# A change to a kernel

A Trainium2 kernel in raw Bass for eight cores. Each change is traced through the code before it is run; then its result is given, and at the end why.

## The inputs

From the reference program:

~~~python
D_MODEL = 1024
BATCH = 8
SEQ = 2048
DEPTH = 1
D_CONV = 1024
CONV_W = 3
N_HEADS = 16
HEAD_DIM = 64
N_KV = 4
GROUP = N_HEADS // N_KV
D_ATT = N_HEADS * HEAD_DIM
D_KV = N_KV * HEAD_DIM
CMP_LEN = 32
CMP_STRIDE = 16
CMP_HID = 128
SLC_LEN = 64
N_SEL = 8
WINDOW = 512
Q_BLOCK = 64
N_MIXERS = 2
NORM_EPS = 1e-6
SPLITS = (D_CONV, D_CONV, D_CONV, D_CONV,
          D_ATT,
          D_KV, D_KV, D_KV, D_KV, D_KV, D_KV,
          3 * N_HEADS,
          D_ATT,
          N_MIXERS * D_MODEL)
N_IN = 4 * D_CONV + 2 * D_ATT + 6 * D_KV + 3 * N_HEADS + N_MIXERS * D_MODEL
def setup_inputs(seed: int = 0) -> dict:
    key = jax.random.key(seed)
    ks = jax.random.split(key, 16)
    nrm = lambda k, shape, scale: jax.random.normal(k, shape, jnp.float32) * scale
    return {
        "x": nrm(ks[0], (BATCH, SEQ, D_MODEL), 1.0),
        "norm_w": 1.0 + nrm(ks[1], (DEPTH, D_MODEL), 0.02),
        "w_in": nrm(ks[2], (DEPTH, D_MODEL, N_IN), D_MODEL ** -0.5),
        "conv_w": nrm(ks[3], (DEPTH, CONV_W, D_CONV), CONV_W ** -0.5),
        "conv_b": nrm(ks[4], (DEPTH, D_CONV), 0.02),
        "cmp_pe_k": nrm(ks[5], (DEPTH, CMP_LEN, HEAD_DIM), 0.1),
        "cmp_pe_v": nrm(ks[6], (DEPTH, CMP_LEN, HEAD_DIM), 0.1),
        "cmp_w1_k": nrm(ks[7], (DEPTH, CMP_LEN * HEAD_DIM, CMP_HID), (CMP_LEN * HEAD_DIM) ** -0.5),
        "cmp_w2_k": nrm(ks[8], (DEPTH, CMP_HID, HEAD_DIM), CMP_HID ** -0.5),
        "cmp_w1_v": nrm(ks[9], (DEPTH, CMP_LEN * HEAD_DIM, CMP_HID), (CMP_LEN * HEAD_DIM) ** -0.5),
        "cmp_w2_v": nrm(ks[10], (DEPTH, CMP_HID, HEAD_DIM), CMP_HID ** -0.5),
        "w_proj_a": nrm(ks[11], (DEPTH, D_CONV, D_MODEL), D_CONV ** -0.5),
        "w_proj_b": nrm(ks[12], (DEPTH, D_ATT, D_MODEL), D_ATT ** -0.5),
        "w_out": nrm(ks[13], (DEPTH, D_MODEL, D_MODEL), D_MODEL ** -0.5),
        "final_norm_w": 1.0 + nrm(ks[14], (D_MODEL,), 0.02),
    }
~~~

## The kernel

This version passes the check below. Parts that the changes do not touch are left out, as marked.

~~~python
from collections import namedtuple
import ml_dtypes
import numpy as np
import concourse.bass as bass
import concourse.mybir as mybir
from concourse.bass_utils import run_bass_kernel_spmd
F32 = mybir.dt.float32
BF16 = mybir.dt.bfloat16
AF = mybir.ActivationFunctionType
ALU = mybir.AluOpType
D = 1024
T = 2048
NH = 16
NG = 4
HD = 64
N_IN = 9776
NEG = -30000.0
EPS = 1e-6
O_HA, O_B, O_C, O_ZA, O_Q = 0, 1024, 2048, 3072, 4096
O_KC, O_VC, O_KS, O_VS, O_KW, O_VW = 5120, 5376, 5632, 5888, 6144, 6400
O_GN, O_ZB, O_GM = 6656, 6704, 7728
NCMP = 127
def _bf16r(x):
    u = np.ascontiguousarray(x, dtype=np.float32).view(np.uint32).astype(np.uint64)
    r = ((u + 0x7FFF + ((u >> 16) & 1)) >> 16) << 16
    return (r & 0xFFFFFFFF).astype(np.uint32).view(np.float32)
def _consts():
# ... lines 28 to 32 left out
    tt = np.arange(T)
    key = np.arange(T)
    alk = np.stack([np.ones(T), np.ones(T), 64.0 * (key // 64), 64.0 * (key // 64), key % 64, key % 64, 64.0 * (key // 64), key % 64]).astype(np.float32)
    E = NEG * (key[None, :] // 64 == np.arange(32)[:, None]).astype(np.float32)
# ... lines 37 to 40 left out
    blk = np.arange(NCMP)[None, :]
    row = np.arange(32)[:, None]
    kc = np.stack([np.concatenate([alc, np.zeros((24, NCMP)), NEG * (blk == 32 * tg - 1 + row)], 0) for tg in range(4)], 1)
    c["kaug_c"] = np.tile(kc[:, :, None, :], (1, 1, NG, 1)).reshape(64, 4, NG * NCMP).astype(np.float32)
# ... lines 45 to 64 left out
    c["vcc"] = np.tile(vcc[:, None, :], (1, NG, 1))
# ... lines 66 to 68 left out
    F = np.where(forced, 100.0, np.where(j <= cur, 0.0, -100.0)).astype(np.float32)
    c["fimp"] = np.ascontiguousarray(F.reshape(16, 128, 32).transpose(1, 0, 2))
    return {n: np.ascontiguousarray(a).astype(ml_dtypes.bfloat16) for n, a in c.items()}
_CONST_SHAPES = {"ident": [128, 128], "tri": [128, 2, 128], "kaug_s": [64, T], "kaug_w": [32, T],
                 "kaug_c": [64, 4, NG * NCMP], "stair": [32, T], "qal": [8, NH, T], "vcc": [NCMP, NG, 33],
                 "fimp": [128, 16, 32]}
_IN_SHAPES = {"x": [T, D], "w_in": [D, N_IN], "nw_b": [128, D], "conv_wT": [128, 8, 3], "conv_bT": [128, 8],
              "peT_k": [64, 64], "peT_v": [64, 64], "w1k": [2048, 128], "w1v": [2048, 128],
              "w2k": [128, 64], "w2v": [128, 64], "wpa": [D, D], "wpb": [D, D], "wo": [D, D], "fnw_b": [128, D]}
NX = 10
Step = namedtuple("Step", "n kind G g tg hl pieces width first last unit c w")
Piece = namedtuple("Piece", "kt r lo hi off")
Job = namedtuple("Job", "k seg kind a b i n slot")
CONV_UNITS = [0, 2, 2, 3, 0, 2, 2, 3, 0, 2, 2, 3, 1, 3, 3, 4]
O_CONV = {"h": O_HA, "c": O_C, "a": O_ZA, "b": O_B}
CONV_KINDS = "hcab"
def _plan_steps():
    segs, n, unit, c, w = {}, 0, 0, 0, 0
    def add(seg, kind, G, hl, banks):
        nonlocal n, unit, c, w
        tg = G % 4
# ... lines 90 to 106 left out
        tg = G % 4
# ... lines 108 to 115 left out
def _parts(kind):
    return 4 if kind == "n" else 8
# ... lines 118 to 124 left out
        g, tg = G // 4, G % 4
# ... lines 126 to 164 left out
SEGS = _plan_steps()
STEPS = [s for seg in sorted(SEGS) for s in SEGS[seg]]
N_STEPS = len(STEPS)
JOBS, QUOTA = _plan_jobs(SEGS)
FRONT = [j for j in JOBS if j.seg < 0]
DENSE = [j for j in JOBS if j.seg >= 0]
JOB = {(j.kind, j.a, j.b): j for j in JOBS}
SEG_END = {seg: SEGS[seg][-1].n + 1 for seg in SEGS}
def build_nc():
    nc = bass.Bass("TRN2", target_bir_lowering=False)
    dr = {}
    for n, s in list(_IN_SHAPES.items()) + list(_CONST_SHAPES.items()):
        dr[n] = nc.dram_tensor(n, s, BF16 if n in _CONST_SHAPES else F32, kind="ExternalInput").ap()
    out_d = nc.dram_tensor("out", [T, D], F32, kind="ExternalOutput").ap()
    a_d = nc.dram_tensor("scr_a", [8, 128, T], BF16, kind="Internal").ap().rearrange("k p t -> p k t")
    b_d = nc.dram_tensor("scr_b", [8, 128, T], BF16, kind="Internal").ap().rearrange("k p t -> p k t")
# ... lines 181 to 184 left out
    PS = [nc.alloc_psum_tensor("psb%d" % i, [128, 512], F32) for i in range(8)]
    psbf = lambda i: PS[i][:, :].bitcast(BF16)
    total = 212000 // 32 * 32
    arena = nc.alloc_sbuf_tensor("s_arena", [128, total // 4], F32)
    base = nc.sbuf_base - total
    place = {"at": 0, "end": total}
    def ar(n, shp, dt):
        size = -(-int(np.prod(shp[1:])) * (4 if dt == F32 else 2) // 32) * 32
        t = nc.alloc_sbuf_tensor_at("s_" + n, shp, dt, offset=base + place["at"])
        place["at"] += size
        assert place["at"] <= place["end"], (n, place["at"], place["end"])
        return t
    hT = ar("hT", [128, 8, T], BF16)
    ident = ar("ident", [128, 128], BF16)
# ... lines 199 to 201 left out
    at_KS = place["at"]
# ... lines 203 to 205 left out
    Q = ar("Q", [128, 4, T], BF16)
    at_V = place["at"]
    V2s = [ar("V2%d" % i, [128, 16, 2, 65], BF16) for i in range(2)]
    wa = [ar("wa%d" % i, [128, 8, 256], BF16) for i in range(4)]
    at_wc = place["at"]
    wc = [ar("wc%d" % i, [128, 8, 128], BF16) for i in range(8)]
    at_u = place["at"]
# ... lines 213 to 216 left out
    KC = ar("KC", [128, 4, NG * NCMP], BF16)
    VC = ar("VC", [NCMP, NG, 97], BF16)
# ... lines 219 to 233 left out
    at_M2 = place["at"]
# ... lines 235 to 240 left out
    obts = [ar("obt%d" % i, [128, 256], BF16) for i in range(4)]
    at_M2_end = place["at"]
# ... lines 243 to 260 left out
    xns = [nc.alloc_sbuf_tensor_at("s_xn%d" % i, [128, D], BF16, offset=base + at_u + 2048 * i) for i in range(4)]
    def wslot(n, off, shp):
        return nc.alloc_sbuf_tensor_at("s_" + n, shp, BF16, offset=base + off)
    at_wa = at_V + 2 * 4160
    tail_at = [at_wa + 2 * 4096, at_wa + 3 * 4096, at_KS, at_KS + 2 * 4096, at_V, at_wa, at_wa + 4096,
               at_wc, at_wc + 4096, at_wc + 2 * 4096, at_wc + 3 * 4096, at_u, at_u + 4096,
               at_KS + 4096, at_KS + 3 * 4096, at_V + 4160]
    wt = [wslot("wt%d" % i, off, [128, 8, 256]) for i, off in enumerate(tail_at)]
    wos = [wslot("wo%d" % i, at_Q + 8192 * i, [128, 8, 512]) for i in range(2)]
    place["at"], place["end"] = at_M1, at_M1_end
    mix0 = ar("mix0", [128, 8, 512], BF16)
    sgs = [[ar("sg%d" % (2 * p + i), [128, 512], F32) for i in range(2)] for p in range(2)]
    ms = [ar("m%d" % i, [128, 512], F32) for i in range(2)]
    xr = [ar("xr%d" % i, [128, D], F32) for i in range(2)]
    fnw = ar("fnw", [128, D], F32)
    place["at"], place["end"] = at_M2, at_M2_end
    mix1 = ar("mix1", [128, 8, 512], BF16)
    a1 = ar("ta1", [128, 8, 512], BF16)
    b1 = ar("tb1", [128, 8, 512], BF16)
    xr.append(ar("xr2", [128, D], F32))
    os_ = [ar("os%d" % i, [128, D], F32) for i in range(2)]
    junk2 = ar("junk2", [128, D], BF16)
    tas, tbs, mixs = [a0, a1], [b0, b1], [mix0, mix1]
    sem = nc.alloc_semaphore
    l_id, l_cst, l_kcvc, l_aug, l_cw1, l_gn, l_nw, l_fnw = [sem("ld_" + n) for n in ("ident", "cst", "kcvc", "kaug", "w1", "wgn", "nw", "fnw")]
    l_x = [sem("ld_x%d" % i) for i in range(NX)]
# ... lines 287 to 289 left out
    l_wt = [sem("ld_wt%d" % i) for i in range(16)]
    l_wo = sem("ld_wo")
    l_a = [sem("ld_a%d" % i) for i in range(2)]
    l_b = [sem("ld_b%d" % i) for i in range(2)]
    l_xr = [sem("ld_xr%d" % i) for i in range(3)]
    t_a = [sem("st_a%d" % i) for i in range(3)]
# ... lines 296 to 300 left out
    s_job = sem("dense_mm")
    s_kce, s_kco, s_q, s_k, s_v = [sem(n) for n in ("kcvc_even", "kcvc_odd", "Q", "KSKW", "V2")]
    s_zt, s_zs, s_nq, s_oT = [sem(n) for n in ("z_tanh", "zsil", "Qsel", "obT")]
    s_has, s_u, s_y0, s_y1, s_y2, s_st, s_sz, s_yb, s_oa = [sem(n) for n in ("has", "u", "y_tap2", "y_tap1", "y_tap0", "sz_tanh", "sz", "y_gate", "out_a")]
    s_pb, s_pbe, s_cm, s_hid, s_c2, s_kcv = [sem(n) for n in ("pebias_mm", "pebias", "cmp_mm", "cmp_hid", "cmp2_mm", "KCVC")]
    s_S, s_exp, s_pv, s_O = [sem(n) for n in ("scores", "exp", "pv", "O_unit")]
    s_oc, s_r1, s_r2, s_ci, s_im = [sem(n) for n in ("O_cmp", "csum", "crecip", "cimp", "impacc")]
    s_impm, s_top, s_sel = [sem(n) for n in ("impm", "top8", "negw")]
    s_cf1, s_cf2, s_cf3 = sem("osum"), sem("orecip"), sem("ocoef")
    s_pr, s_o1, s_o2, s_ob = [sem(n) for n in ("prod", "o_add1", "o_add2", "obt")]
    s_pt, s_sg0, s_sg1, s_m, s_mb, s_mix = [sem(n) for n in ("tail_mm", "sig0", "sig1", "mix_a", "mix_b", "mixT")]
    s_po, s_xadd, s_fs, s_fq, s_fr, s_fo = [sem(n) for n in ("out_mm", "resid", "fmeansq", "frms", "frrms", "fout")]
# ... lines 313 to 316 left out
    def wa_loads(i):
        return sum(4 if wa_blocks[m][0] == "KV" else 1 for m in range(i % 4, i + 1, 4))
    def wa_last_job(i):
        name = wa_blocks[i]
        if name == "KC":
            return JOB["kc", 1, 3]
        if name == "VC":
            return JOB["kc", 3, 3]
        kind, g = name
        return {"Q": JOB["Q", 4 * g + 3, 1], "KV": JOB["V", g, 3]}.get(kind) or JOB["z", 4 * g + 3, 1]
    def tcols(tg):
        return slice(tg * 512, (tg + 1) * 512)
    def read_out(j):
        return {"kc": (s_kce, 2 * j.i + 2), "Q": (s_q, 2 * j.i + 2), "K": (s_k, 2 * j.i + 2),
                "V": (s_v, j.i + 1), "z": (s_zs, j.i + 1), "n": (s_nq, 4 * j.i + 4), "o": (s_oT, j.i + 1),
                "h": (s_has, j.i + 1), "c": (s_u, j.i + 1), "a": (s_sz, j.i + 1), "b": (s_yb, j.i + 1)}[j.kind]
    def pe_transpose_x(tt):
        tensor.wait_ge(s_xn, tt + 1)
        if tt >= 2:
            tensor.wait_ge(s_hT, tt - 1)
        pv = psbf(tt % 2)
        for k in range(8):
            mm = tensor.transpose(pv[:, k * 128:(k + 1) * 128], xns[tt % 4][:, k * 128:(k + 1) * 128], ident[:, :])
        mm.then_inc(s_xT, 1)
# ... lines 341 to 413 left out
        for tt in range(4):
            pe_transpose_x(tt)
        dense = pe_dense(FRONT, 4)
        for tg in range(4):
# ... lines 418 to 425 left out
    def pe_gates():
        tensor.wait_ge(l_gn, 16)
        for tt in range(16):
            for k in range(8):
                mm = tensor.matmul(PS[6 + tt // 8][:, (tt % 8) * 48:(tt % 8 + 1) * 48], hT[:, k, tt * 128:(tt + 1) * 128],
                                   wgn[:, k, :], start=(k == 0), stop=(k == 7))
            mm.then_inc(s_gn, 1)
# ... lines 433 to 443 left out
        def second(e):
            tensor.wait_ge(s_hid, e + 1)
            if e >= 2:
                tensor.wait_ge(s_kcv, e - 1)
            if e % 2 == 0:
                tensor.matmul(PS[2][0:64, 0:NCMP], w2k[:, :], hids[0][:, 0:NCMP], start=True, stop=True).then_inc(s_c2, 1)
            else:
                tensor.matmul(PS[3][0:NCMP, 0:64], hids[1][:, 0:NCMP], w2v[:, :], start=True, stop=True).then_inc(s_c2, 1)
# ... lines 452 to 481 left out
    def pe_pv(s):
        tensor.wait_ge(s_exp, s.n + 1)
        P, acc = Pbs[s.n % 4], PS[3 + s.unit % 3]
        if s.first and s.unit >= 3:
            old = [o for o in STEPS if o.unit == s.unit - 3 and o.last][0]
            if old.kind == "c":
                tensor.wait_ge(s_ci, old.c + 1)
            else:
                tensor.wait_ge(s_O, old.w + 1)
        if s.kind == "c":
            m = 32 * s.tg + 31
            for i in range(4):
                mm = tensor.matmul(acc[:, i * 97:(i + 1) * 97], P[0:m, i * 128:(i + 1) * 128], VC[0:m, s.g, :], start=True, stop=True)
        else:
            vb = 0 if s.kind == "s" else 1
            for p in s.pieces:
                for i in range(p.lo, p.hi + 1):
                    at = p.off + 128 * (i - p.lo)
                    mm = tensor.matmul(acc[:, i * 65:(i + 1) * 65], P[:, at:at + 128], V2s[s.g % 2][:, p.kt, vb, :],
                                       start=(s.first and p.off == 0 and i == p.lo), stop=(s.last and i == p.hi), skip_group_check=True)
        mm.then_inc(s_pv, 1)
    def pe_attention():
        tensor.wait_ge(s_kcv, 8)
# ... lines 505 to 508 left out
        tensor.wait_ge(s_pbe, 2)
        tensor.wait_ge(s_q, 12)
        tensor.wait_ge(l_q[0], 16 * 2)
        dense = pe_dense(DENSE, 2)
        for s in STEPS:
            if s.G < 15 and s.kind == "w" and s.first and s.hl == 0:
                tensor.wait_ge(l_q[(s.G + 1) % 4], 16 * 2 * ((s.G + 1) // 4 + 1))
# ... lines 516 to 523 left out
                pe_pv(STEPS[s.n - 2])
        pe_pv(STEPS[-2])
        pe_pv(STEPS[-1])
    def pe_out(tt, banks):
        tensor.wait_ge(s_mix, 8 * (tt // 4 + 1))
        if tt == 0:
            tensor.wait_ge(l_wo, 16 * 2)
        if 1 <= tt <= 12:
            tensor.wait_ge(s_xadd, 2 * tt)
        for hf in range(2):
            for k in range(8):
                mm = tensor.matmul(PS[banks[hf]][:, :], mixs[(tt // 4) % 2][:, k, (tt % 4) * 128:(tt % 4 + 1) * 128], wos[hf][:, k, :],
                                   start=(k == 0), stop=(k == 7))
        mm.then_inc(s_po, 1)
    def pe_tail():
        tensor.wait_ge(s_exp, N_STEPS)
        tensor.wait_ge(s_O, 128)
        for j in DENSE[-2:]:
            tensor.wait_ge(*read_out(j))
        it = 0
        for tg in range(4):
            for c in range(8):
                for q, (blk, evac) in enumerate(((0, s_sg0), (2, s_m), (1, s_sg1), (3, s_mb))):
                    m = 4 * it + q
                    if m >= 6:
                        tensor.wait_ge((s_sg0, s_m, s_sg1, s_mb)[(m - 6) % 4], (m - 6) // 4 + 1)
                    if tg == 0 and c % 2 == 0:
                        tensor.wait_ge(l_wt[4 * (c // 2) + blk], 16)
                    if c == 0 and q == 1:
                        tensor.wait_ge(l_a[tg % 2], 16 * (tg // 2 + 1))
                    if c == 0 and q == 3:
                        tensor.wait_ge(l_b[tg % 2], 16 * (tg // 2 + 1))
                    for k in range(8):
                        src = (hT[:, k, tcols(tg)], tas[tg % 2][:, k, :], hT[:, k, tcols(tg)], tbs[tg % 2][:, k, :])[q]
                        mm = tensor.matmul(PS[m % 6][:, :], wt[4 * (c // 2) + blk][:, k, (c % 2) * 128:(c % 2 + 1) * 128], src,
                                           start=(k == 0), stop=(k == 7))
                    mm.then_inc(s_pt, 1)
                it += 1
                if tg == 0 and c == 3:
                    tensor.wait_ge(s_oT, 15)
                    for i in range(4):
                        tensor.wait_ge(s_ob, 60 + i + 1)
                        for cc in range(2):
                            mm = tensor.transpose(psbf(6)[:, cc * 512 + i * 128:cc * 512 + (i + 1) * 128],
                                                  obts[i][:, cc * 128:(cc + 1) * 128], ident[:, :])
                    mm.then_inc(s_job, 1)
                    tensor.wait_ge(s_oT, 16)
                if tg and c % 2 == 1:
                    pe_out(4 * (tg - 1) + c // 2, (6, 7))
        tensor.wait_ge(s_mix, 32)
        for i, banks in enumerate(((6, 7), (0, 1), (2, 3), (4, 5))):
            pe_out(12 + i, banks)
    def act_square(tt):
        scalar.wait_ge(l_x[tt % NX], 16 * (tt // NX + 1))
        scalar.activation(junk[:, :], xts[tt % NX][:, :], AF.Square, scale=1.0 / 32, accum_out=stat[:, tt:tt + 1]).then_inc(s_ms, 1)
        scalar.wait_ge(s_ms, tt + 1)
        scalar.activation(stat[:, 16 + tt:17 + tt], stat[:, tt:tt + 1], AF.Sqrt, bias=EPS).then_inc(s_rt, 1)
    def act_hT(tt):
        scalar.wait_ge(s_xT, tt + 1)
        scalar.copy(hT[:, :, tt * 128:(tt + 1) * 128], psbf(tt % 2).rearrange("p (k t) -> p k t", k=8)).then_inc(s_hT, 1)
        if tt + 3 < 16:
            act_square(tt + 3)
    def act_job(j):
        if j.kind in ("K", "V", "n", "o", "c", "b"):
            return
        scalar.wait_ge(s_job, j.k + 1)
        if j.kind == "kc":
            dst = (kcTs, vcTs)[j.a // 2][2 * (j.a % 2) + 1]
# ... lines 592 to 609 left out
    def act_front():
        for tt in range(3):
            act_square(tt)
        for tt in range(4):
            act_hT(tt)
        for tg in range(4):
            for q in range(4):
                act_job(FRONT[4 * tg + q])
                if tg < 3:
                    act_hT(4 * tg + 4 + q)
        for j in FRONT[16:]:
            act_job(j)
    def act_gates():
        for hf in range(2):
            scalar.wait_ge(s_gn, 8 * hf + 8)
            scalar.activation(gates[:, 8 * hf:8 * hf + 8, :], PS[6 + hf][:, 0:384].rearrange("p (t c) -> p t c", t=8),
                              AF.Sigmoid).then_inc(s_gat, 1)
    def act_compress():
        for which in range(2):
            scalar.wait_ge(s_pb, which + 1)
            scalar.copy(stat[:, 48 + which:49 + which], PS[4 + which][:, 0:1]).then_inc(s_pbe, 1)
        scalar.wait_ge(s_pbe, 2)
        for e in range(8):
            scalar.wait_ge(s_cm, e + 1)
            if e >= 2:
                scalar.wait_ge(s_c2, e - 1)
            scalar.activation(hids[e % 2][:, 0:NCMP], PS[e % 2][:, 0:NCMP], AF.Silu, bias=stat[:, 48 + e % 2:49 + e % 2]).then_inc(s_hid, 1)
        act_gates()
# ... lines 638 to 652 left out
    def act_tail():
        scalar.wait_ge(s_oa, 32)
        scalar.wait_ge(s_zs, 32)
        def mean_square(tt):
            scalar.wait_ge(s_xadd, 2 * tt + 2)
            scalar.activation(junk2[:, :], xr[tt % 3][:, :], AF.Square, scale=1.0 / 32, accum_out=stat[:, 50 + tt:51 + tt]).then_inc(s_fs, 1)
            scalar.wait_ge(s_fs, tt + 1)
            scalar.activation(stat[:, 70 + tt:71 + tt], stat[:, 50 + tt:51 + tt], AF.Sqrt, bias=EPS).then_inc(s_fq, 1)
        it = 0
        for tg in range(4):
            for c in range(8):
                p = it % 2
                scalar.wait_ge(s_pt, 4 * it + 1)
                if it >= 2:
                    scalar.wait_ge(s_mix, it - 1)
                scalar.activation(sgs[p][0][:, :], PS[(4 * it) % 6][:, :], AF.Sigmoid).then_inc(s_sg0, 1)
                scalar.wait_ge(s_pt, 4 * it + 3)
                scalar.activation(sgs[p][1][:, :], PS[(4 * it + 2) % 6][:, :], AF.Sigmoid).then_inc(s_sg1, 1)
                it += 1
                if tg and c % 2 == 0 and (tg > 1 or c):
                    mean_square(4 * (tg - 1) + c // 2 - 1)
        for tt in range(11, 16):
            mean_square(tt)
    def dve_xn(tt):
        vector.wait_ge(s_rt, tt + 1)
        vector.reciprocal(stat[:, 32 + tt:33 + tt], stat[:, 16 + tt:17 + tt]).then_inc(s_rs, 1)
        vector.wait_ge(s_rs, tt + 1)
        if tt >= 4:
            vector.wait_ge(s_xT, tt - 3)
        vector.scalar_tensor_tensor(out=xns[tt % 4][:, :], in0=xts[tt % NX][:, :], scalar=stat[:, 32 + tt:33 + tt],
                                    in1=nwb[:, :], op0=ALU.mult, op1=ALU.mult).then_inc(s_xn, 1)
    def dve_job(j):
        if j.kind == "Q":
            return
        if j.kind == "z":
            vector.wait_ge(s_zt, j.i + 1)
            if j.a >= 2:
                vector.wait_ge(s_ob, 4 * (j.a - 1))
            vector.scalar_tensor_tensor(out=zsil[j.a % 2][:, 2 * j.b:2 * j.b + 2, :], in0=zth[j.i % 2].rearrange("p (i c) -> p i c", i=2),
                                        scalar=1.0, in1=PS[j.slot][:, :].rearrange("p (i c) -> p i c", i=2),
                                        op0=ALU.add, op1=ALU.mult).then_inc(s_zs, 1)
            return
        if j.kind == "h":
            return
        if j.kind == "a":
            vector.wait_ge(s_st, j.i + 1)
            vector.scalar_tensor_tensor(out=sz[j.i % 2][:, :], in0=sz[j.i % 2][:, :], scalar=1.0, in1=PS[j.slot][:, :],
                                        op0=ALU.add, op1=ALU.mult).then_inc(s_sz, 1)
            return
        vector.wait_ge(s_job, j.k + 1)
        if j.kind == "kc":
            dst = (kcTs, vcTs)[j.a // 2][2 * (j.a % 2)]
            for e in range(2):
                vector.tensor_copy(dst[64 * e:64 * e + 64, :, 32 * j.b:32 * j.b + 32, :].rearrange("d a c b -> d c a b"),
                                   PS[j.slot][0:64, :].rearrange("d (c a b e) -> d c a b e", a=4, b=2, e=2)[:, :, :, :, e]).then_inc(s_kce, 1)
        elif j.kind == "K":
            vector.tensor_copy(KSs[j.a % 2][0:64, tcols(j.b)], PS[j.slot][0:64, :]).then_inc(s_k, 1)
            vector.tensor_copy(KWs[j.a % 2][0:64, tcols(j.b)], PS[j.slot][64:128, :]).then_inc(s_k, 1)
        elif j.kind == "V":
            vector.tensor_copy(V2s[j.a % 2][:, 4 * j.b:4 * j.b + 4, :, 0:64],
                               PS[j.slot][:, :].rearrange("p (i b d) -> p i b d", i=4, b=2)).then_inc(s_v, 1)
        elif j.kind == "n":
            for hl in range(4):
                vector.tensor_copy(Q[96:128, hl, tcols(j.a % 4)], psbf(j.slot)[0:32, 0:512]).then_inc(s_nq, 1)
        elif j.kind == "o":
            dve_obt(j.a, j.slot)
        elif j.kind == "c":
            o, ct, p = 2 + j.b * 512, j.a, j.i % 2
            vector.wait_ge(s_has, j.i + 1)
            vector.tensor_tensor(u[:, o:o + 512], PS[j.slot][:, :], has[p][:, :], op=ALU.mult).then_inc(s_u, 1)
            vector.wait_ge(s_u, j.i + 1)
            if j.i >= 2:
                vector.wait_ge(s_oa, j.i - 1)
            vector.tensor_scalar(y[p][:, :], u[:, o:o + 512], cwT[:, ct, 2:3], cbT[:, ct:ct + 1], op0=ALU.mult, op1=ALU.add).then_inc(s_y0, 1)
            vector.wait_ge(s_y0, j.i + 1)
            vector.scalar_tensor_tensor(out=y[p][:, :], in0=u[:, o - 1:o + 511], scalar=cwT[:, ct, 1:2], in1=y[p][:, :],
                                        op0=ALU.mult, op1=ALU.add).then_inc(s_y1, 1)
            vector.wait_ge(s_y1, j.i + 1)
            vector.scalar_tensor_tensor(out=y[p][:, :], in0=u[:, o - 2:o + 510], scalar=cwT[:, ct, 0:1], in1=y[p][:, :],
                                        op0=ALU.mult, op1=ALU.add).then_inc(s_y2, 1)
        elif j.kind == "b":
            p = j.i % 2
            vector.wait_ge(s_y2, j.i + 1)
            vector.tensor_tensor(y[p][:, :], PS[j.slot][:, :], y[p][:, :], op=ALU.mult).then_inc(s_yb, 1)
            vector.wait_ge(s_yb, j.i + 1)
            vector.wait_ge(s_sz, j.i + 1)
            if j.i >= 3:
                vector.wait_ge(t_a[j.i % 3], 16 * (j.i // 3))
            vector.tensor_tensor(oas[j.i % 3][:, :], y[p][:, :], sz[p][:, :], op=ALU.mult).then_inc(s_oa, 1)
    def dve_obt(G, slot):
        if G >= 2:
            vector.wait_ge(t_b[G % 2], 16 * (G // 2))
        vector.tensor_copy(obs[G % 2][:, :, :], psbf(slot).rearrange("p (j t) -> p j t", j=2)).then_inc(s_oT, 1)
# ... lines 746 to 749 left out
        for tt in range(4):
            dve_xn(tt + 2)
        for tg in range(4):
# ... lines 753 to 758 left out
    def dve_compress():
        vector.wait_ge(l_kcvc, 16 * 2)
        for g in range(NG):
            vector.wait_ge(s_c2, 2 * g + 1)
            vector.tensor_copy(KC[0:64, :, g * NCMP:(g + 1) * NCMP],
                               PS[2][0:64, 0:NCMP].unsqueeze(1).to_broadcast([64, 4, NCMP])).then_inc(s_kcv, 1)
            vector.wait_ge(s_c2, 2 * g + 2)
            vector.tensor_copy(VC[:, g, 0:64], PS[3][0:NCMP, 0:64]).then_inc(s_kcv, 1)
# ... lines 767 to 812 left out
    def dve_attention():
        vector.wait_ge(l_cst, 16 * 4)
        vector.tensor_scalar(cwT[:, :, :], cwT[:, :, :], 0.5, None, op0=ALU.mult).then_inc(s_cw, 1)
        vector.tensor_scalar(cbT[:, :], cbT[:, :], 0.5, None, op0=ALU.mult).then_inc(s_cw, 1)
        vector.wait_ge(s_gat, 2)
        vector.tensor_scalar(gates[:, :, :], gates[:, :, :], 0.5, None, op0=ALU.mult).then_inc(s_cw, 1)
        vector.wait_ge(s_cw, 3)
        vector.memset(u[:, 0:2], 0.0).then_inc(s_cw, 1)
# ... lines 821 to 831 left out
        for j in DENSE[pos:]:
            dve_job(j)
    def dve_residual(tt):
        banks = (6, 7) if tt < 13 else (2 * (tt - 13), 2 * (tt - 13) + 1)
        vector.wait_ge(s_po, tt + 1)
        vector.wait_ge(l_xr[tt % 3], 16 * (tt // 3 + 1))
        for hf in range(2):
            cols = slice(hf * 512, (hf + 1) * 512)
            vector.tensor_tensor(xr[tt % 3][:, cols], PS[banks[hf]][:, :], xr[tt % 3][:, cols], op=ALU.add).then_inc(s_xadd, 1)
    def dve_final(tt):
        vector.wait_ge(s_fq, tt + 1)
        vector.reciprocal(stat[:, 90 + tt:91 + tt], stat[:, 70 + tt:71 + tt]).then_inc(s_fr, 1)
        vector.wait_ge(s_fr, tt + 1)
        vector.wait_ge(s_xadd, 2 * tt + 2)
        if tt >= 2:
            vector.wait_ge(t_out[tt % 2], 16 * (tt // 2))
        vector.scalar_tensor_tensor(out=os_[tt % 2][:, :], in0=xr[tt % 3][:, :], scalar=stat[:, 90 + tt:91 + tt], in1=fnw[:, :],
                                    op0=ALU.mult, op1=ALU.mult).then_inc(s_fo, 1)
    def dve_tail():
        vector.wait_ge(l_fnw, 16)
        it = 0
        for tg in range(4):
            for c in range(8):
                p = it % 2
                vector.wait_ge(s_sg0, it + 1)
                vector.wait_ge(s_pt, 4 * it + 2)
                if it >= 2:
                    vector.wait_ge(s_mix, it - 1)
                vector.tensor_tensor(ms[p][:, :], PS[(4 * it + 1) % 6][:, :], sgs[p][0][:, :], op=ALU.mult).then_inc(s_m, 1)
                vector.wait_ge(s_sg1, it + 1)
                vector.wait_ge(s_pt, 4 * it + 4)
                vector.tensor_tensor(sgs[p][1][:, :], PS[(4 * it + 3) % 6][:, :], sgs[p][1][:, :], op=ALU.mult).then_inc(s_mb, 1)
                vector.wait_ge(s_m, it + 1)
                vector.wait_ge(s_mb, it + 1)
                if it >= 16 and c == 0:
                    vector.wait_ge(s_po, 4 * (tg - 1))
                vector.tensor_tensor(mixs[tg % 2][:, c, :], ms[p][:, :], sgs[p][1][:, :], op=ALU.add).then_inc(s_mix, 1)
                it += 1
                if tg == 0 and c == 3:
                    vector.wait_ge(s_job, len(JOBS) + 1)
                    dve_obt(15, 6)
                if tg and c % 2 == 0 and (tg > 1 or c):
                    dve_final(4 * (tg - 1) + c // 2 - 2) if 4 * (tg - 1) + c // 2 >= 2 else None
                    dve_residual(4 * (tg - 1) + c // 2 - 1)
        for tt in range(11, 16):
            dve_final(tt - 1)
            dve_residual(tt)
        dve_final(15)
    def load_wa(i):
        name = wa_blocks[i]
        if i >= 4:
            gpsimd.wait_ge(s_job, wa_last_job(i - 4).k + 1)
        if name in ("KC", "VC"):
            off = O_KC if name == "KC" else O_VC
            gpsimd.dma_start(out=wa[i % 4][:, :, :], in_=wv["w_in"][:, :, off:off + 256]).then_inc(l_wa[i % 4], 16)
        elif name[0] == "KV":
            for q, off in enumerate((O_KS, O_KW, O_VS, O_VW)):
                off += 64 * name[1]
                gpsimd.dma_start(out=wa[i % 4][:, :, 64 * q:64 * q + 64], in_=wv["w_in"][:, :, off:off + 64]).then_inc(l_wa[i % 4], 16)
        else:
            off = (O_Q if name[0] == "Q" else O_ZB) + 256 * name[1]
            gpsimd.dma_start(out=wa[i % 4][:, :, :], in_=wv["w_in"][:, :, off:off + 256]).then_inc(l_wa[i % 4], 16)
    def load_conv(ct):
        for i, kind in enumerate(CONV_KINDS):
            s = 4 * (ct % 2) + i
            if ct >= 2:
                gpsimd.wait_ge(s_job, JOB[kind, ct - 2, 3].k + 1)
            off = O_CONV[kind] + 128 * ct
            gpsimd.dma_start(out=wc[s][:, :, :], in_=wv["w_in"][:, :, off:off + 128]).then_inc(l_wc[s], 16)
    def load_tail(i):
        cp, kind = i // 4, i % 4
        src, off = (("w_in", O_GM), ("w_in", O_GM + D), ("wpa", 0), ("wpb", 0))[kind]
        gpsimd.dma_start(out=wt[i][:, :, :], in_=wv[src][:, :, off + 256 * cp:off + 256 * cp + 256]).then_inc(l_wt[i], 16)
# ... lines 905 to 925 left out
    def pool_combine(G):
        O_st, tg = O_sts[G % 2], G % 4
        gpsimd.wait_ge(s_cf3, G + 1)
        for i in range(4):
            n = 4 * G + i
            if n:
                gpsimd.wait_ge(s_o2, n)
            gpsimd.tensor_tensor(prod[:, :, :, :], O_st[:, :, i, :, 0:64],
                                 coef2[:, :, i, :].unsqueeze(3).to_broadcast([128, 3, 4, 64]), op=ALU.mult).then_inc(s_pr, 1)
            gpsimd.wait_ge(s_pr, n + 1)
            if n:
                gpsimd.wait_ge(s_ob, n)
            gpsimd.tensor_tensor(o4[:, :], prod[:, 0, :, :].rearrange("p h d -> p (h d)"),
                                 prod[:, 1, :, :].rearrange("p h d -> p (h d)"), op=ALU.add).then_inc(s_o1, 1)
            gpsimd.wait_ge(s_o1, n + 1)
            gpsimd.tensor_tensor(o4[:, :], o4[:, :], prod[:, 2, :, :].rearrange("p h d -> p (h d)"), op=ALU.add).then_inc(s_o2, 1)
            gpsimd.wait_ge(s_o2, n + 1)
            gpsimd.wait_ge(s_zs, 2 * G + i // 2 + 1)
            if G:
                gpsimd.wait_ge(s_job, JOB["o", G - 1, 0].k + 1)
            gpsimd.tensor_tensor(obts[i][:, :], o4[:, :], zsil[G % 2][:, i, :], op=ALU.mult).then_inc(s_ob, 1)
    def pool_attention():
        for G in range(16):
# ... lines 949 to 965 left out
            if G == 12:
                gpsimd.wait_ge(s_pv, SEG_END[11])
                for i in range(5):
                    load_tail(i)
            if G == 13:
                gpsimd.wait_ge(s_job, JOB["Q", 15, 1].k + 1)
                load_tail(5)
        gpsimd.wait_ge(s_job, JOB["z", 15, 1].k + 1)
        gpsimd.wait_ge(s_y2, 32)
        for i in range(6, 13):
            load_tail(i)
        gpsimd.wait_ge(s_S, N_STEPS)
        load_tail(13)
        load_tail(14)
        pool_combine(15)
        gpsimd.wait_ge(s_pv, N_STEPS)
        load_tail(15)
        for hf in range(2):
            gpsimd.dma_start(out=wos[hf][:, :, :], in_=wv["wo"][:, :, 512 * hf:512 * hf + 512]).then_inc(l_wo, 16)
    def sp_qaug(G):
        s = G % 4
        if G >= 4:
            sync.wait_ge(s_S, SEG_END[G - 4])
        sync.dma_start(out=Q[96:128, :, tcols(s)], in_=dr["stair"][:, tcols(s)].unsqueeze(1).to_broadcast([32, 4, 512])).then_inc(l_q[s], 16)
        sync.dma_start(out=Q[64:72, :, tcols(s)], in_=dr["qal"][:, 4 * (G // 4):4 * (G // 4) + 4, tcols(s)]).then_inc(l_q[s], 16)
    def sp_front():
        def load_x(tt):
            if tt >= NX:
                sync.wait_ge(s_xn, tt - NX + 1)
            sync.dma_start(out=xts[tt % NX][:, :], in_=xv[tt]).then_inc(l_x[tt % NX], 16)
        sync.dma_start(out=ident[:, :], in_=dr["ident"]).then_inc(l_id, 16)
        load_x(0)
        sync.dma_start(out=nwb[:, :], in_=dr["nw_b"]).then_inc(l_nw, 16)
        for tt in range(1, 5):
            load_x(tt)
# ... lines 1001 to 1004 left out
        for tt in range(5, 16):
            load_x(tt)
        sync.dma_start(out=KC[64:128, :, :], in_=dr["kaug_c"]).then_inc(l_kcvc, 16)
        sync.dma_start(out=VC[:, :, 64:97], in_=dr["vcc"]).then_inc(l_kcvc, 16)
        for i in range(2):
            sync.dma_start(out=KSs[i][64:128, :], in_=dr["kaug_s"]).then_inc(l_aug, 16)
            sync.dma_start(out=KWs[i][64:96, :], in_=dr["kaug_w"]).then_inc(l_aug, 16)
        sync.wait_ge(s_zero, 2)
        for G in range(3):
            sp_qaug(G)
    def sp_attention():
        for G in range(16):
            if G + 3 < 16:
                sp_qaug(G + 3)
            for j in DENSE:
                if j.seg == G and j.kind == "b":
                    sync.wait_ge(s_oa, j.i + 1)
                    sync.dma_start(out=a_d[:, j.a, tcols(j.b)], in_=oas[j.i % 3][:, :]).then_inc(t_a[j.i % 3], 16)
                elif j.seg == G and j.kind == "o":
                    sp_store_b(j.a)
    def sp_store_b(G):
        sync.wait_ge(s_oT, G + 1)
        sync.dma_start(out=b_d[:, 2 * (G // 4):2 * (G // 4) + 2, tcols(G % 4)], in_=obs[G % 2][:, :, :]).then_inc(t_b[G % 2], 16)
    def sp_load_b(tg):
        sync.wait_ge(t_b[tg % 2], 16 * (6 + tg // 2 + 1))
        if tg >= 2:
            sync.wait_ge(s_pt, 32 * (tg - 1))
        sync.dma_start(out=tbs[tg % 2][:, :, :], in_=b_d[:, :, tcols(tg)]).then_inc(l_b[tg % 2], 16)
    def sp_load_a(tg):
        for i in range(3):
            sync.wait_ge(t_a[i], 16 * len(range(i, 32, 3)))
        if tg >= 2:
            sync.wait_ge(s_pt, 32 * (tg - 1))
        sync.dma_start(out=tas[tg % 2][:, :, :], in_=a_d[:, :, tcols(tg)]).then_inc(l_a[tg % 2], 16)
    def sp_tail():
        def load_x(tt):
            if tt >= 3:
                sync.wait_ge(s_fo, tt - 2)
            sync.dma_start(out=xr[tt % 3][:, :], in_=xv[tt]).then_inc(l_xr[tt % 3], 16)
        def store(tt):
            sync.wait_ge(s_fo, tt + 1)
            sync.dma_start(out=ov[tt], in_=os_[tt % 2][:, :]).then_inc(t_out[tt % 2], 16)
        sp_load_b(0)
        sp_load_a(0)
        sync.wait_ge(s_O, 128)
        sync.wait_ge(s_oa, 32)
        sync.wait_ge(s_zs, 32)
        sync.dma_start(out=fnw[:, :], in_=dr["fnw_b"]).then_inc(l_fnw, 16)
        load_x(0)
        load_x(1)
        sync.wait_ge(s_ob, 64)
        load_x(2)
        sp_load_a(1)
        sp_load_b(1)
        sp_store_b(15)
        sp_load_a(2)
        sp_load_b(2)
        for tt in range(16):
            if tt == 4:
                sp_load_a(3)
                sp_load_b(3)
            store(tt)
            if tt + 3 < 16:
                load_x(tt + 3)
        for i in range(2):
            sync.wait_ge(t_out[i], 16 * 8)
# ... lines 1071 to 1076 left out
_NC_CACHE = {}
# ... lines 1078 to 1109 left out
~~~

## The check

Each version is built for the chip and then run in the instruction-level simulator with its race detector on. The run must end, and the outputs must be finite and agree with the reference within bounds. A version can fail by a data race, a semaphore race, a deadlock, NaN or inf, wrong values, a read of memory that it has not written, or a refusal by the build. The simulator fills memory that was never written with NaN and refuses most reads of bytes that still belong to an earlier tile.

## Change 1, to the kernel above

~~~diff
--- before.py
+++ after.py
@@ -76,6 +76,7 @@
               "peT_k": [64, 64], "peT_v": [64, 64], "w1k": [2048, 128], "w1v": [2048, 128],
               "w2k": [128, 64], "w2v": [128, 64], "wpa": [D, D], "wpb": [D, D], "wo": [D, D], "fnw_b": [128, D]}
 NX = 10
+JOB_BANKS = 2
 Step = namedtuple("Step", "n kind G g tg hl pieces width first last unit c w")
 Piece = namedtuple("Piece", "kt r lo hi off")
 Job = namedtuple("Job", "k seg kind a b i n slot")
@@ -169,6 +170,7 @@
 FRONT = [j for j in JOBS if j.seg < 0]
 DENSE = [j for j in JOBS if j.seg >= 0]
 JOB = {(j.kind, j.a, j.b): j for j in JOBS}
+TAIL = [(half, cp, 2 * half + i, 2 * cp + e) for half in range(2) for cp in range(4) for i in range(2) for e in range(2)]
 SEG_END = {seg: SEGS[seg][-1].n + 1 for seg in SEGS}
 def build_nc():
     nc = bass.Bass("TRN2", target_bir_lowering=False)
@@ -262,24 +264,24 @@
     def wslot(n, off, shp):
         return nc.alloc_sbuf_tensor_at("s_" + n, shp, BF16, offset=base + off)
     at_wa = at_V + 2 * 4160
-    tail_at = [at_wa + 2 * 4096, at_wa + 3 * 4096, at_KS, at_KS + 2 * 4096, at_V, at_wa, at_wa + 4096,
-               at_wc, at_wc + 4096, at_wc + 2 * 4096, at_wc + 3 * 4096, at_u, at_u + 4096,
-               at_KS + 4096, at_KS + 3 * 4096, at_V + 4160]
-    wt = [wslot("wt%d" % i, off, [128, 8, 256]) for i, off in enumerate(tail_at)]
     wos = [wslot("wo%d" % i, at_Q + 8192 * i, [128, 8, 512]) for i in range(2)]
+    mix1 = wslot("mix1", at_u, [128, 8, 512])
     place["at"], place["end"] = at_M1, at_M1_end
     mix0 = ar("mix0", [128, 8, 512], BF16)
     sgs = [[ar("sg%d" % (2 * p + i), [128, 512], F32) for i in range(2)] for p in range(2)]
-    ms = [ar("m%d" % i, [128, 512], F32) for i in range(2)]
-    xr = [ar("xr%d" % i, [128, D], F32) for i in range(2)]
-    fnw = ar("fnw", [128, D], F32)
-    place["at"], place["end"] = at_M2, at_M2_end
-    mix1 = ar("mix1", [128, 8, 512], BF16)
     a1 = ar("ta1", [128, 8, 512], BF16)
     b1 = ar("tb1", [128, 8, 512], BF16)
-    xr.append(ar("xr2", [128, D], F32))
+    place["at"], place["end"] = at_M2, at_M2_end
+    at_late = place["at"]
+    place["at"] += 2 * 4096
+    xr = [ar("xr%d" % i, [128, D], F32) for i in range(3)]
+    fnw = ar("fnw", [128, D], F32)
     os_ = [ar("os%d" % i, [128, D], F32) for i in range(2)]
     junk2 = ar("junk2", [128, D], BF16)
+    tail_at = [at_wa + 2 * 4096, at_wa + 3 * 4096, at_KS, at_KS + 2 * 4096, at_V, at_wa, at_wa + 4096,
+               at_wc, at_wc + 4096, at_wc + 2 * 4096, at_wc + 3 * 4096, at_KS + 4096, at_KS + 3 * 4096, at_V + 4160,
+               at_late, at_late + 4096]
+    wt = [wslot("wt%d" % i, off, [128, 8, 256]) for i, off in enumerate(tail_at)]
     tas, tbs, mixs = [a0, a1], [b0, b1], [mix0, mix1]
     sem = nc.alloc_semaphore
     l_id, l_cst, l_kcvc, l_aug, l_cw1, l_gn, l_nw, l_fnw = [sem("ld_" + n) for n in ("ident", "cst", "kcvc", "kaug", "w1", "wgn", "nw", "fnw")]
@@ -509,7 +511,7 @@
         tensor.wait_ge(s_pbe, 2)
         tensor.wait_ge(s_q, 12)
         tensor.wait_ge(l_q[0], 16 * 2)
-        dense = pe_dense(DENSE, 2)
+        dense = pe_dense(DENSE, JOB_BANKS)
         for s in STEPS:
             if s.G < 15 and s.kind == "w" and s.first and s.hl == 0:
                 tensor.wait_ge(l_q[(s.G + 1) % 4], 16 * 2 * ((s.G + 1) // 4 + 1))
@@ -524,12 +526,22 @@
                 pe_pv(STEPS[s.n - 2])
         pe_pv(STEPS[-2])
         pe_pv(STEPS[-1])
-    def pe_out(tt, banks):
-        tensor.wait_ge(s_mix, 8 * (tt // 4 + 1))
+    def tail_bank(m):
+        return (m % 64) % 6
+    def out_banks(tt):
+        return ((6, 7), (0, 1), (2, 3), (4, 5))[tt % 4]
+    def pe_out(tt):
+        half, i = tt // 8, tt % 8
+        if i == 0:
+            tensor.wait_ge(s_mix, 16 * half + 14)
+        elif i == 1:
+            tensor.wait_ge(s_mix, 16 * half + 16)
         if tt == 0:
             tensor.wait_ge(l_wo, 16 * 2)
-        if 1 <= tt <= 12:
-            tensor.wait_ge(s_xadd, 2 * tt)
+            tensor.wait_ge(s_oT, 16)
+        if tt >= 4:
+            tensor.wait_ge(s_xadd, 2 * (tt - 3))
+        banks = out_banks(tt)
         for hf in range(2):
             for k in range(8):
                 mm = tensor.matmul(PS[banks[hf]][:, :], mixs[(tt // 4) % 2][:, k, (tt % 4) * 128:(tt % 4 + 1) * 128], wos[hf][:, k, :],
@@ -538,41 +550,37 @@
     def pe_tail():
         tensor.wait_ge(s_exp, N_STEPS)
         tensor.wait_ge(s_O, 128)
-        for j in DENSE[-2:]:
+        for j in DENSE[-JOB_BANKS:]:
             tensor.wait_ge(*read_out(j))
-        it = 0
-        for tg in range(4):
-            for c in range(8):
-                for q, (blk, evac) in enumerate(((0, s_sg0), (2, s_m), (1, s_sg1), (3, s_mb))):
-                    m = 4 * it + q
-                    if m >= 6:
-                        tensor.wait_ge((s_sg0, s_m, s_sg1, s_mb)[(m - 6) % 4], (m - 6) // 4 + 1)
-                    if tg == 0 and c % 2 == 0:
-                        tensor.wait_ge(l_wt[4 * (c // 2) + blk], 16)
-                    if c == 0 and q == 1:
-                        tensor.wait_ge(l_a[tg % 2], 16 * (tg // 2 + 1))
-                    if c == 0 and q == 3:
-                        tensor.wait_ge(l_b[tg % 2], 16 * (tg // 2 + 1))
-                    for k in range(8):
-                        src = (hT[:, k, tcols(tg)], tas[tg % 2][:, k, :], hT[:, k, tcols(tg)], tbs[tg % 2][:, k, :])[q]
-                        mm = tensor.matmul(PS[m % 6][:, :], wt[4 * (c // 2) + blk][:, k, (c % 2) * 128:(c % 2 + 1) * 128], src,
-                                           start=(k == 0), stop=(k == 7))
-                    mm.then_inc(s_pt, 1)
-                it += 1
-                if tg == 0 and c == 3:
-                    tensor.wait_ge(s_oT, 15)
-                    for i in range(4):
-                        tensor.wait_ge(s_ob, 60 + i + 1)
-                        for cc in range(2):
-                            mm = tensor.transpose(psbf(6)[:, cc * 512 + i * 128:cc * 512 + (i + 1) * 128],
-                                                  obts[i][:, cc * 128:(cc + 1) * 128], ident[:, :])
-                    mm.then_inc(s_job, 1)
-                    tensor.wait_ge(s_oT, 16)
-                if tg and c % 2 == 1:
-                    pe_out(4 * (tg - 1) + c // 2, (6, 7))
-        tensor.wait_ge(s_mix, 32)
-        for i, banks in enumerate(((6, 7), (0, 1), (2, 3), (4, 5))):
-            pe_out(12 + i, banks)
+        for it, (half, cp, tg, c) in enumerate(TAIL):
+            for q, blk in enumerate((0, 2, 1, 3)):
+                m = 4 * it + q
+                if m % 64 >= 6:
+                    tensor.wait_ge((s_sg0, s_m, s_sg1, s_mb)[(m - 6) % 4], (m - 6) // 4 + 1)
+                elif half:
+                    tensor.wait_ge(s_xadd, 2 * (5 + m % 64 // 2) + m % 2 + 1)
+                if half == 0 and tg == 0 and c % 2 == 0:
+                    tensor.wait_ge(l_wt[4 * cp + blk], 16)
+                if c == 0 and q == 1:
+                    tensor.wait_ge(l_a[tg % 2], 16 * (half + 1))
+                if c == 0 and q == 3:
+                    tensor.wait_ge(l_b[tg % 2], 16 * (half + 1))
+                for k in range(8):
+                    src = (hT[:, k, tcols(tg)], tas[tg % 2][:, k, :], hT[:, k, tcols(tg)], tbs[tg % 2][:, k, :])[q]
+                    mm = tensor.matmul(PS[tail_bank(m)][:, :], wt[4 * cp + blk][:, k, (c % 2) * 128:(c % 2 + 1) * 128], src,
+                                       start=(k == 0), stop=(k == 7))
+                mm.then_inc(s_pt, 1)
+            if it == 7:
+                tensor.wait_ge(s_oT, 15)
+                for i in range(4):
+                    tensor.wait_ge(s_ob, 60 + i + 1)
+                    for cc in range(2):
+                        mm = tensor.transpose(psbf(6)[:, cc * 512 + i * 128:cc * 512 + (i + 1) * 128],
+                                              obts[i][:, cc * 128:(cc + 1) * 128], ident[:, :])
+                mm.then_inc(s_job, 1)
+            if it % 16 == 15:
+                for i in range(8):
+                    pe_out(8 * half + i)
     def act_square(tt):
         scalar.wait_ge(l_x[tt % NX], 16 * (tt // NX + 1))
         scalar.activation(junk[:, :], xts[tt % NX][:, :], AF.Square, scale=1.0 / 32, accum_out=stat[:, tt:tt + 1]).then_inc(s_ms, 1)
@@ -658,21 +666,17 @@
             scalar.activation(junk2[:, :], xr[tt % 3][:, :], AF.Square, scale=1.0 / 32, accum_out=stat[:, 50 + tt:51 + tt]).then_inc(s_fs, 1)
             scalar.wait_ge(s_fs, tt + 1)
             scalar.activation(stat[:, 70 + tt:71 + tt], stat[:, 50 + tt:51 + tt], AF.Sqrt, bias=EPS).then_inc(s_fq, 1)
-        it = 0
-        for tg in range(4):
-            for c in range(8):
-                p = it % 2
-                scalar.wait_ge(s_pt, 4 * it + 1)
-                if it >= 2:
-                    scalar.wait_ge(s_mix, it - 1)
-                scalar.activation(sgs[p][0][:, :], PS[(4 * it) % 6][:, :], AF.Sigmoid).then_inc(s_sg0, 1)
-                scalar.wait_ge(s_pt, 4 * it + 3)
-                scalar.activation(sgs[p][1][:, :], PS[(4 * it + 2) % 6][:, :], AF.Sigmoid).then_inc(s_sg1, 1)
-                it += 1
-                if tg and c % 2 == 0 and (tg > 1 or c):
-                    mean_square(4 * (tg - 1) + c // 2 - 1)
-        for tt in range(11, 16):
-            mean_square(tt)
+        for it in range(32):
+            p = it % 2
+            scalar.wait_ge(s_pt, 4 * it + 1)
+            if it >= 2:
+                scalar.wait_ge(s_mix, it - 1)
+            scalar.activation(sgs[p][0][:, :], PS[tail_bank(4 * it)][:, :], AF.Sigmoid).then_inc(s_sg0, 1)
+            scalar.wait_ge(s_pt, 4 * it + 3)
+            scalar.activation(sgs[p][1][:, :], PS[tail_bank(4 * it + 2)][:, :], AF.Sigmoid).then_inc(s_sg1, 1)
+            if it % 16 == 15:
+                for i in range(8):
+                    mean_square(it // 16 * 8 + i)
     def dve_xn(tt):
         vector.wait_ge(s_rt, tt + 1)
         vector.reciprocal(stat[:, 32 + tt:33 + tt], stat[:, 16 + tt:17 + tt]).then_inc(s_rs, 1)
@@ -832,7 +836,7 @@
         for j in DENSE[pos:]:
             dve_job(j)
     def dve_residual(tt):
-        banks = (6, 7) if tt < 13 else (2 * (tt - 13), 2 * (tt - 13) + 1)
+        banks = out_banks(tt)
         vector.wait_ge(s_po, tt + 1)
         vector.wait_ge(l_xr[tt % 3], 16 * (tt // 3 + 1))
         for hf in range(2):
@@ -845,38 +849,33 @@
         vector.wait_ge(s_xadd, 2 * tt + 2)
         if tt >= 2:
             vector.wait_ge(t_out[tt % 2], 16 * (tt // 2))
+        if tt == 0:
+            vector.wait_ge(l_fnw, 16)
         vector.scalar_tensor_tensor(out=os_[tt % 2][:, :], in0=xr[tt % 3][:, :], scalar=stat[:, 90 + tt:91 + tt], in1=fnw[:, :],
                                     op0=ALU.mult, op1=ALU.mult).then_inc(s_fo, 1)
     def dve_tail():
-        vector.wait_ge(l_fnw, 16)
-        it = 0
-        for tg in range(4):
-            for c in range(8):
-                p = it % 2
-                vector.wait_ge(s_sg0, it + 1)
-                vector.wait_ge(s_pt, 4 * it + 2)
-                if it >= 2:
-                    vector.wait_ge(s_mix, it - 1)
-                vector.tensor_tensor(ms[p][:, :], PS[(4 * it + 1) % 6][:, :], sgs[p][0][:, :], op=ALU.mult).then_inc(s_m, 1)
-                vector.wait_ge(s_sg1, it + 1)
-                vector.wait_ge(s_pt, 4 * it + 4)
-                vector.tensor_tensor(sgs[p][1][:, :], PS[(4 * it + 3) % 6][:, :], sgs[p][1][:, :], op=ALU.mult).then_inc(s_mb, 1)
-                vector.wait_ge(s_m, it + 1)
-                vector.wait_ge(s_mb, it + 1)
-                if it >= 16 and c == 0:
-                    vector.wait_ge(s_po, 4 * (tg - 1))
-                vector.tensor_tensor(mixs[tg % 2][:, c, :], ms[p][:, :], sgs[p][1][:, :], op=ALU.add).then_inc(s_mix, 1)
-                it += 1
-                if tg == 0 and c == 3:
-                    vector.wait_ge(s_job, len(JOBS) + 1)
-                    dve_obt(15, 6)
-                if tg and c % 2 == 0 and (tg > 1 or c):
-                    dve_final(4 * (tg - 1) + c // 2 - 2) if 4 * (tg - 1) + c // 2 >= 2 else None
-                    dve_residual(4 * (tg - 1) + c // 2 - 1)
-        for tt in range(11, 16):
-            dve_final(tt - 1)
-            dve_residual(tt)
-        dve_final(15)
+        for it, (half, cp, tg, c) in enumerate(TAIL):
+            p = it % 2
+            vector.wait_ge(s_sg0, it + 1)
+            vector.wait_ge(s_pt, 4 * it + 2)
+            vector.tensor_tensor(sgs[p][0][:, :], PS[tail_bank(4 * it + 1)][:, :], sgs[p][0][:, :], op=ALU.mult).then_inc(s_m, 1)
+            vector.wait_ge(s_sg1, it + 1)
+            vector.wait_ge(s_pt, 4 * it + 4)
+            vector.tensor_tensor(sgs[p][1][:, :], PS[tail_bank(4 * it + 3)][:, :], sgs[p][1][:, :], op=ALU.mult).then_inc(s_mb, 1)
+            vector.wait_ge(s_m, it + 1)
+            vector.wait_ge(s_mb, it + 1)
+            if it == 16:
+                vector.wait_ge(s_po, 8)
+            vector.tensor_tensor(mixs[tg % 2][:, c, :], sgs[p][0][:, :], sgs[p][1][:, :], op=ALU.add).then_inc(s_mix, 1)
+            if it == 7:
+                vector.wait_ge(s_job, len(JOBS) + 1)
+                dve_obt(15, 6)
+            if it % 16 == 15:
+                for i in range(8):
+                    dve_residual(8 * half + i)
+                    if i:
+                        dve_final(8 * half + i - 1)
+                dve_final(8 * half + 7)
     def load_wa(i):
         name = wa_blocks[i]
         if i >= 4:
@@ -971,14 +970,18 @@
                 gpsimd.wait_ge(s_job, JOB["Q", 15, 1].k + 1)
                 load_tail(5)
         gpsimd.wait_ge(s_job, JOB["z", 15, 1].k + 1)
-        gpsimd.wait_ge(s_y2, 32)
-        for i in range(6, 13):
+        load_tail(6)
+        gpsimd.wait_ge(s_job, JOB["b", 7, 3].k + 1)
+        for i in range(7, 11):
             load_tail(i)
         gpsimd.wait_ge(s_S, N_STEPS)
+        load_tail(11)
+        load_tail(12)
+        gpsimd.wait_ge(s_pv, N_STEPS)
         load_tail(13)
+        pool_combine(15)
+        gpsimd.wait_ge(s_ob, 64)
         load_tail(14)
-        pool_combine(15)
-        gpsimd.wait_ge(s_pv, N_STEPS)
         load_tail(15)
         for hf in range(2):
             gpsimd.dma_start(out=wos[hf][:, :, :], in_=wv["wo"][:, :, 512 * hf:512 * hf + 512]).then_inc(l_wo, 16)
@@ -1020,6 +1023,9 @@
                 if j.seg == G and j.kind == "b":
                     sync.wait_ge(s_oa, j.i + 1)
                     sync.dma_start(out=a_d[:, j.a, tcols(j.b)], in_=oas[j.i % 3][:, :]).then_inc(t_a[j.i % 3], 16)
+                    if j.i == 28:
+                        sp_load_a(0)
+                        sp_load_b(0)
                 elif j.seg == G and j.kind == "o":
                     sp_store_b(j.a)
     def sp_store_b(G):
@@ -1028,13 +1034,13 @@
     def sp_load_b(tg):
         sync.wait_ge(t_b[tg % 2], 16 * (6 + tg // 2 + 1))
         if tg >= 2:
-            sync.wait_ge(s_pt, 32 * (tg - 1))
+            sync.wait_ge(s_pt, 8 * tg + 40)
         sync.dma_start(out=tbs[tg % 2][:, :, :], in_=b_d[:, :, tcols(tg)]).then_inc(l_b[tg % 2], 16)
     def sp_load_a(tg):
         for i in range(3):
-            sync.wait_ge(t_a[i], 16 * len(range(i, 32, 3)))
+            sync.wait_ge(t_a[i], 16 * len(range(i, 29 if tg == 0 else 32, 3)))
         if tg >= 2:
-            sync.wait_ge(s_pt, 32 * (tg - 1))
+            sync.wait_ge(s_pt, 8 * tg + 40)
         sync.dma_start(out=tas[tg % 2][:, :, :], in_=a_d[:, :, tcols(tg)]).then_inc(l_a[tg % 2], 16)
     def sp_tail():
         def load_x(tt):
@@ -1044,25 +1050,22 @@
         def store(tt):
             sync.wait_ge(s_fo, tt + 1)
             sync.dma_start(out=ov[tt], in_=os_[tt % 2][:, :]).then_inc(t_out[tt % 2], 16)
-        sp_load_b(0)
-        sp_load_a(0)
+        sync.wait_ge(s_cf3, 16)
+        sync.wait_ge(s_S, N_STEPS)
         sync.wait_ge(s_O, 128)
         sync.wait_ge(s_oa, 32)
         sync.wait_ge(s_zs, 32)
-        sync.dma_start(out=fnw[:, :], in_=dr["fnw_b"]).then_inc(l_fnw, 16)
-        load_x(0)
-        load_x(1)
-        sync.wait_ge(s_ob, 64)
-        load_x(2)
         sp_load_a(1)
         sp_load_b(1)
+        sync.wait_ge(s_ob, 64)
+        sync.dma_start(out=fnw[:, :], in_=dr["fnw_b"]).then_inc(l_fnw, 16)
+        for tt in range(3):
+            load_x(tt)
         sp_store_b(15)
-        sp_load_a(2)
-        sp_load_b(2)
+        for tg in range(2, 4):
+            sp_load_a(tg)
+            sp_load_b(tg)
         for tt in range(16):
-            if tt == 4:
-                sp_load_a(3)
-                sp_load_b(3)
             store(tt)
             if tt + 3 < 16:
                 load_x(tt + 3)
~~~

### Trace

1. Hunks in order.
- `JOB_BANKS = 2` and `TAIL`: 32 tuples (half, cp, tg, c).
- Layout: mix1 to `at_u`; ta1/tb1 into M1; xr, fnw, os, junk2 and two late weight slots in M2; `ms` removed; `tail_at` permuted.
- PE tail: `tail_bank`, `out_banks`, `pe_out` in two batches of eight.
- ACT tail and DVE tail: same order, products made in place in `sgs`.
- Pool: order and waits of `load_tail(6..15)`.
- SP: loads of a and b for tg 0 moved into `sp_attention`; the waits of the later loads altered.

2. Index order. Within a half, it = 4·cp + 2·i + e, tg = 2·half + i, c = 2·cp + e. it 0,1 are tg 0 c 0,1; it 2,3 are tg 1 c 0,1; it 7 is tg 1 c 3; it 13 is tg 0 c 7; it 15 is tg 1 c 7; it 16 is tg 2 c 0. All 32 (tg, c) pairs occur once.

3. M1 space. Old: 8192 + 8192 + ms 4096 + xr 8192 + fnw 4096 = 32768. New: 8192 + 8192 + ta1 8192 + tb1 8192 = 32768. M2 old: 24576 + 4096 + 8192 + 2048 = 38912; new: 8192 + 12288 + 4096 + 8192 + 2048 = 34816. Both fit. `obts` are M2's last 2048 bytes, so they start at 36864 or above. The new objects end at 34816, so no load lands on `obts`.

4. PE bank reuse in half 0. m%64 ≥ 6 waits for the evacuation of m−6, which sits in the same bank. m=6 waits s_sg1? (m−6)%4 = 0 gives s_sg0 ≥ 1, the reader of m=0. m=63 waits for m=57, q=1, s_m ≥ 15: it 14. Correct.

5. Output batch of half 0. tt=0 uses banks 6,7 and waits s_mix ≥ 14, covering it 13, the last tg 0 column. Bank 6 held the transposes; `tensor.wait_ge(s_oT, 16)` sits at tt=0. Bank 7 is covered by `read_out` of the last two dense jobs. tt=1 uses banks 0,1, last filled by m=60,61; s_mix ≥ 16 implies all of it 15 has been read. tt=2,3 use banks 2–5 under the same wait. tt=4 waits s_xadd ≥ 2, the residual of tt=0 in banks 6,7.

6. Is the return to the mixing matmuls guarded? m=64 (bank 0) waits 2·5+0+1 = 11, the first half of tt=5, whose banks are (0,1). m=65 waits 12; m=66 waits 13 (tt=6, bank 2); m=69 waits 16 (tt=7, bank 5). Exact. tt=8 waits s_xadd ≥ 10 (tt=4, banks 6,7) and s_mix ≥ 30; tt=9 waits s_mix ≥ 32 before banks 0,1.

7. `mixs` reuse. it 16 writes mix0, read by tt 0–3; `vector.wait_ge(s_po, 8)` covers tt 0–7, hence mix1 as well.

8. `sgs` in place and the removed DVE wait `s_mix ≥ it−1`. It guarded `ms`, which is gone. ACT still waits s_mix ≥ it−1 before refilling sgs[p], and DVE waits s_sg0 and s_sg1 before touching either. Each product has one PSUM input, which the Trainium skill's PSUM page allows. The sum waits s_m and s_mb of its own trip.

9. mix1 at `at_u`: 8192 bytes, the extent of the old wt11 and wt12 there. First write is at it 2 by DVE, after s_sg0 ≥ 3. ACT raises that only after s_oa ≥ 32, so the convolution's use of `u` is over.

10. Weight slots. wt 11,12 lie on KS and KW bytes, loaded after s_S = N_STEPS. wt13 on V2s[1] now follows s_pv = N_STEPS. wt6 on wa1 follows the last z job; the dropped s_y2 wait concerned convolution buffers, and wa holds none. wt 7–10 on wc follow job b(7,3); `_plan_jobs` is left out, but `CONV_KINDS` ends with b. wt 14,15 at the M2 start follow `pool_combine(15)` and s_ob ≥ 64, with s_cf3 = 16 waited inside; PE first reads wt14 at it 12, under its l_wt wait.

11. Could Pool's order lock? `pool_combine(15)` now follows s_pv = N_STEPS. The printed PE attention code has no wait on s_ob, though parts are left out. PE needs wt 0–7 before its transposes at it 7, all loaded before the combine, and wt 8 on only from it 8. No cycle.

12. SP inside `sp_attention`. The CONV_UNITS sums give 28 units before segment 15, so unit 28 should be that segment's first. The added `sp_load_a(0)` waits t_a counts 10, 10, 9: i = 0..28, all issued earlier on SP and none later yet, so the counts are exact. The tg 0 columns are i = 0, 4, ..., 28, all inside. `sp_load_b(0)` waits t_b[0] ≥ 112: G = 0, 2, ..., 12. If job o of 12 followed this point SP would hang; the plan is unseen, but a segment-15 position leaves G=12 well behind. Could store 14 mix into the count? `dve_obt(14)` itself waits t_b[0] ≥ 112, so store 14 cannot begin earlier.

13. Bytes of a0 and b0 when loaded earlier. Their placement lies in left-out lines. The old loads had passed s_oa ≥ 32; the new ones have s_oa ≥ 29. A buffer of units 29–31 sharing those bytes would race; no printed line shows that.

14. SP tail. ta1/tb1 go where ms, xr0, xr1 and fnw were, bytes already reused before s_ob = 64. The new waits keep s_O, s_oa and s_zs, and add s_cf3 = 16 and s_S. The old ms bytes were first written by DVE after those and after a tail matmul; s_O ≥ 128 covers the window and selected units behind the last pv reads.

15. Reload counts. tg 2 waits s_pt ≥ 56: it 13 ends at 4·13+4 = 56, the last reader of tas[0] and tbs[0]. tg 3 waits 64, after it 15. PE at it 16 waits l_a[0] ≥ 32. sp_load_b(3) wants t_b[1] ≥ 128, and `sp_store_b(15)` is issued ahead of it; that needs s_oT = 16 from it 7, whose inputs were loaded earlier.

16. Output ring. DVE does residual(0), residual(1), final(0), residual(2), final(1), residual(3). residual(3) needs load_x(3), which needs s_fo ≥ 1: final(0), already done. final(0) needs s_fq from ACT's mean_square(0), which needs s_xadd ≥ 2. ACT finishes its eight before it 16, and PE resumes on s_xadd. No circle. fnw is waited at tt=0 before its first read.

17. Weighing. No printed line gives a fault. The riskiest new access is the early load of a0 and b0: its DRAM side is closed by the t_a and t_b counts, its SBUF side rests on unseen placement. Next is the bank handover between halves, closed by `tensor.wait_ge(s_xadd, 2 * (5 + m % 64 // 2) + m % 2 + 1)`. The forecast is a pass; if not, a race on a0 or b0 would be met first.

Verdict before the run: it passes the check (chance of passing: 77 in 100).

### Result

The version passed the check. It also gave the right result on a Trainium2 chip.

## Why change 1 passed

A near version failed with a data race:

~~~text
RaceCondition: Single-core race (core 0)
WRITE(s_sg0_150) without proper synchronization with prior op READ(s_oas2_81) that updates st_a2 to 160, but this WRITE only waited on st_a2 >= 144. The prior op is SDMA packets on HWDGE queue of SP (qSPDynamicHW) engines 0,1,2,3,4,5,6,7,8,9,10,11,12,13,14,15 (#105 on engine 0).
Prior Instruction I-18503 :  SP DMACopy out=[dt.bfloat16@scr_a_set+1835520:[[2048, 128], [1, 512]]] in=[dt.bfloat16@s_oas2_81_set:[[512, 128], [1, 512]]] queue=qSPDynamicHW mode=Copy oob_is_err=True cce_op=AluOpType.bypass single_packet=False ant_dge_precooked=True  update:S[st_a2]+=16
[cut]
~~~

From that version to this one:

~~~diff
--- before.py
+++ after.py
@@ -268,8 +268,8 @@
     mix1 = wslot("mix1", at_u, [128, 8, 512])
     place["at"], place["end"] = at_M1, at_M1_end
+    mix0 = ar("mix0", [128, 8, 512], BF16)
+    sgs = [[ar("sg%d" % (2 * p + i), [128, 512], F32) for i in range(2)] for p in range(2)]
     a1 = ar("ta1", [128, 8, 512], BF16)
     b1 = ar("tb1", [128, 8, 512], BF16)
-    mix0 = ar("mix0", [128, 8, 512], BF16)
-    sgs = [[ar("sg%d" % (2 * p + i), [128, 512], F32) for i in range(2)] for p in range(2)]
     place["at"], place["end"] = at_M2, at_M2_end
     at_late = place["at"]
~~~

The easiest place to break is the bytes in M1 that the convolution's staging tile `oas[2]` also holds. In the near version ta1 and tb1 came first, so by the printed sizes (8192 bytes each, `sgs` 4 × 2048) sg0 began 24576 bytes into M1. There ACT's sigmoid write met SP's store of `oas[2]`. The store goes to scr_a+1835520 = 7 × 262144 + 512, column tile 7, block 1, and raises st_a2 to 160: unit 29, the tenth on that semaphore. The writer knew only 144, which likely came through `scalar.wait_ge(s_oa, 32)` from DVE's ring wait `vector.wait_ge(t_a[j.i % 3], 16 * (j.i // 3))`, 16 × 9 for unit 29. s_oa says that the tile was filled, not that the DMA has finished reading it.

Here mix0 and `sgs` take the first 16384 bytes, as in the earlier passing kernel, and tb1 takes 24576 to 32768. Its writer is SP's load, behind `sp_load_a(1)`, which waits for all stores: 16 × 11, 11 and 10, so 160 on st_a2. In the earlier kernel xr1 began at 24576 and was loaded after the same full counts. The deciding rule, from code and message: a store's full completion count frees its source tile, while the semaphore that says the tile was filled does not; the Trainium skill's DMA page agrees that the full completion count is what to wait for.

The trace in hindsight. Step 14 decided the M1 question, yet it tested ta1 and tb1 against s_O, s_oa, s_zs, s_cf3 and s_S only. It never named the t_a counts in `sp_load_a(1)`, the wait that covers the `oas` stores; step 12 counted t_a only for tg 0. Step 13 asked the right kind of question about a0 and b0, whose placement is left out; the pass settles it in the simulator. Step 12 leaned on the unseen plan for unit 28 and job o of 12, and step 10 on the unseen job order; the pass settles these too. The bank handover of step 6 recounts to 11, 12, 13 and 16.

To carry over. When tiles are permuted inside a reused SBUF region, check for each tile's new bytes that its first writer is ordered after the reads of every DMA still reading the old tile, as a wait for that DMA's full completion count ensures, not merely after the semaphore that says the old tile was filled.
